# A change to a kernel

A Trainium2 kernel in raw Bass. Each change is traced through the code before it is run; then its result is given, and at the end why.

## The inputs

From the reference program:

~~~python
D_MODEL = 1024
BATCH = 1
SEQ = 512
DEPTH = 4
N_MIXERS = 3
EPS = 1e-6
CHUNK = 128
A_WIDTH = 2 * D_MODEL
A_GROUPS = 8
A_GROUP_DIM = A_WIDTH // A_GROUPS
HEAD_DIM = 128
B_HEADS = D_MODEL // HEAD_DIM
B_PATTERNS = ((128, 1), (512, 4), (2048, 16))
N_B_GROUPS = len(B_PATTERNS)
B_WIDTH = B_HEADS * HEAD_DIM
B_IN_WIDTH = 3 * N_B_GROUPS * B_WIDTH + B_WIDTH
ROPE_DIM = HEAD_DIM // 4
ROPE_THETA = 500000.0
POOL_SIZES = (2, 4, 8, 16)
N_POOL = len(POOL_SIZES)
C_WIDTH = 2 * D_MODEL
C_GROUP = C_WIDTH // N_POOL
N_A = (DEPTH + 2) // 3
N_B = (DEPTH + 1) // 3
N_C = DEPTH // 3
DEPTH_2 = 2
CHUNK_2 = 64
Q_BLOCK = 128
RMS_EPS = 1e-6
LN_EPS = 1e-5
ROPE_FRACTION = 4
DIFF_HEADS = D_MODEL // 256
DIFF_HEAD_DIM = 64
DIFF_WIDTH = DIFF_HEADS * 2 * DIFF_HEAD_DIM
CONV_CHANNELS = D_MODEL - DIFF_WIDTH
CONV_WIDTH = 31
SSM_CHANNELS = D_MODEL // 4
SSM_GROUP = 16
SSM_GROUPS = SSM_CHANNELS // SSM_GROUP
SSM_STATE = 64
DT_MIN = 1e-3
DT_MAX = 1e-1
MLA_V_DIM = 128
def setup_inputs(seed=0):
    out = dict(first_inputs(seed))
    for name, value in second_inputs(seed + 1).items():
        if name != "x":
            out[name + "_2"] = value
    return out
def setup_inputs(seed=0):
    import zlib
    import numpy as np
    out = dict(_drawn_inputs(seed))
    spreads = {}
    factors = {'b_q_gain': 4.858,
     'b_k_gain': 4.257,
     'l0_mix_post_2': 4.047,
     'l0_lambda_q1_2': 8.0,
     'l0_subln_2': 4.998,
     'l0_conv_ln_g_2': 5.233,
     'l0_conv_ln_b_2': 4.889,
     'l0_ffn_pre_2': 3.865,
     'l0_ffn_post_2': 5.583,
     'l1_mix_pre_2': 4.817,
     'l1_mix_post_2': 22.075,
     'l1_a_re_2': 64.0,
     'l1_a_im_2': 22.632,
     'l1_log_dt_2': 25.36,
     'l1_b_re_2': 29.488,
     'l1_b_im_2': 34.072,
     'l1_c_re_2': 29.472,
     'l1_c_im_2': 32.184,
     'l1_b_glu_2': 64.0,
     'l1_q_norm_2': 8.0,
     'l1_kv_norm_2': 6.965,
     'l1_ffn_pre_2': 14.516,
     'l1_ffn_post_2': 31.478}
    for name, (base, spread) in spreads.items():
        noise = np.random.default_rng([zlib.crc32(name.encode()), seed]).standard_normal(out[name].shape)
        drawn = base * np.exp(spread * noise) if base else spread * noise
        out[name] = __import__('jax').numpy.asarray(drawn.astype(out[name].dtype))
    for name, factor in factors.items():
        out[name] = (out[name] * factor).astype(out[name].dtype)
    return out
~~~

## The kernel

This version passes the check below. Parts that the changes do not touch are left out, as marked.

~~~python
import math
from contextlib import ExitStack
import numpy as np
import concourse.bass as bass
from concourse import mybir
from concourse.alu_op_type import AluOpType as ALU
ACT = mybir.ActivationFunctionType
AXIS = mybir.AxisListType
F32 = mybir.dt.float32
F32R = mybir.dt.float32r
I32 = mybir.dt.int32
P = 128
T = 512
D = 1024
KD = D // P
NBLK = T // P
# ... lines 17 to 30 left out
DIFF_HEADS, DIFF_DIM = 4, 64
CONV_TILES, CONV_WIDTH = 4, 31
SSM_TILES = 8
# ... lines 34 to 108 left out
def build(nc, stream, x_in, params_in, const_in, tables_in, ssm_in, x_out):
# ... lines 110 to 115 left out
    with ctx:
        x = sb("x", [P, KD, T])
        h_high = sb("h_high", [P, KD, T], F32R)
        h_low = sb("h_low", [P, KD, T], F32R)
        y_high = sb("y_high", [P, KD, T], F32R)
        y_low = sb("y_low", [P, KD, T], F32R)
# ... lines 122 to 126 left out
        table = sb("table", [P, 2176])
        root = sb("root", [P, T])
        rstd = sb("rstd", [P, T])
        full = sb("full", [P, 2, T])
        sq = sb("sq", [P, T])
        ssq = sb("ssq", [P, T])
# ... lines 133 to 138 left out
        ps = ctx.enter_context(nc.psum_tensor("ps", [P, 8, T], F32))
# ... lines 140 to 148 left out
        def par(name, i=0, n=1):
            return params[:, COLUMNS[name] + i:COLUMNS[name] + i + n]
# ... lines 151 to 163 left out
        y_high_done, y_low_done = sem("y_high_done"), sem("y_low_done")
# ... lines 165 to 196 left out
        o_e_done, o_lin, o_squared, o_sums, o_roots = sem("o_e_done"), sem("o_lin"), sem("o_squared"), sem("o_sums"), sem("o_roots")
        o_rstds, o_normed, o_n_high, o_n_low = sem("o_rstds"), sem("o_normed"), sem("o_n_high"), sem("o_n_low")
        o_rot, o_turned, o_cosed, o_roped = sem("o_rot"), sem("o_turned"), sem("o_cosed"), sem("o_roped")
        o_bu, o_ssm, o_cy, o_taken = sem("o_bu"), sem("o_ssm"), sem("o_cy"), sem("o_taken")
        o_z_high, o_z_low, o_sig, o_gated, o_small = sem("o_z_high"), sem("o_z_low"), sem("o_sig"), sem("o_gated"), sem("o_small")
# ... lines 202 to 219 left out
        def product(pe, u, bank, high, low, ready=None, tiles=KD, mid=None, begun=0):
# ... lines 221 to 296 left out
        def half_root(act, r, hf):
            nc.scalar.activation(norm_spare, con("eps"), ACT.Sqrt)
            act.wait_ge(norm_added, 2 * r + hf + 1)
            nc.scalar.activation(norm_roots[:, 2 * hf:2 * hf + 2], norm_sums_col[:, 2 * hf:2 * hf + 2], ACT.Sqrt,
                                 scale=1.0 / D, bias=con("eps")).then_inc(root_done, 1)
# ... lines 302 to 337 left out
        def low_of(dve, name, k):
            xk, gain, high, low = h_tile(name, k)
# ... lines 340 to 347 left out
        def half_low(dve, name, k, hf):
            xk, gain, high, low = h_tile(name, k)
# ... lines 350 to 360 left out
        def out_product(pe, o, first, y_base, tiles=KD, r=None, last=False, following=None):
# ... lines 362 to 379 left out
        def out_take(dve, o, first, target, fresh=False, r=None, classes=False, last=False, following=None):
            def body(loop, at):
                per = 4 if loop is not None else 0
                for j in range(4):
# ... lines 384 to 393 left out
                    elif classes:
                        ins = nc.vector.tensor_tensor(by_class(tile), by_class(tile), grouped(bank), ALU.add)
                    else:
                        ins = nc.vector.tensor_tensor(tile, tile, bank, ALU.add)
# ... lines 398 to 417 left out
        def a_tensor(pe, a, t, first, o, y_base, r, last=False, following=None):
# ... lines 419 to 464 left out
        def a_scalar(act, a, t, first, o, y_base, r, last=False, following=None):
# ... lines 466 to 498 left out
        def a_vector_part(dve, name, a, t, first, o, y_base, r, last=False, following=None):
# ... lines 500 to 522 left out
            for half in range(2):
                start = first + 16 + 24 * half
                with dve.Fori(0, 4) as i:
                    for j in range(2):
# ... lines 527 to 539 left out
                        bias = a_bs[:, bass.ds(i + 4 * half, 1)].to_broadcast([P, NBLK, P])
# ... lines 541 to 601 left out
        def b_tensor(pe, t, first, o, y_base, r, last=False, following=None):
# ... lines 603 to 637 left out
            for i in range(2):
# ... lines 639 to 644 left out
                for j, u in B_SLOTS:
                    unit = b_unit(first, i, j, u)
                    tile, s, tr, pv, kn = b_steps(j, u)
# ... lines 648 to 730 left out
        def b_scalar(act, first, o, y_base, r, last=False, following=None):
            norm_root(act, R_PRE["b"])
            for i in range(2):
                for n in range(len(B_TAIL) * i, 4 * B_PATTERNS):
                    split_high(act, Unit(first + n + AHEAD, i, B_HALF))
                for j, u in B_SLOTS:
                    unit = b_unit(first, i, j, u)
                    tile, s, tr, pv, kn = b_steps(j, u)
                    if b_split_unit(first, i, j, u) is not None:
                        split_high(act, b_split_unit(first, i, j, u) + AHEAD)
                    if unit is not None:
                        n = B_TILES * j + u
                        if j < BH:
# ... lines 744 to 752 left out
                            nc.scalar.activation(b_tile(j, u), ps[:, n % 2], ACT.Copy,
                                                 scale=gain).then_inc(b_gained, 1)
# ... lines 755 to 790 left out
        def b_vector(dve, first, o, y_base, r, last=False, following=None):
# ... lines 792 to 796 left out
            for i in range(2):
# ... lines 798 to 805 left out
                def gate(m):
# ... lines 807 to 813 left out
                def low(m):
                    n = BH * i + m
                    dve.wait_ge(y_high_done, y_base + n + 1)
                    nc.vector.tensor_tensor(y_low[:, n], full[:, m % 2], y_high[:, n].bitcast(F32),
                                            ALU.subtract).then_inc(y_low_done, 1)
# ... lines 819 to 825 left out
                for j, u in B_SLOTS:
                    unit = b_unit(first, i, j, u)
                    tile, s, tr, pv, kn = b_steps(j, u)
# ... lines 829 to 934 left out
        def tail_tensor(pe, name, o, first, y_base, tiles=KD, begun=0, banks=(6, 7, 6, 7)):
# ... lines 936 to 1004 left out
        def tail_scalar(act, name, o, first, target, split=0):
# ... lines 1006 to 1010 left out
            def square(q):
# ... lines 1012 to 1044 left out
        def tail_vector(dve, name, o, first, target, fresh, split=0, banks=(6, 7, 6, 7)):
# ... lines 1046 to 1058 left out
            def scale(k, hf):
# ... lines 1060 to 1070 left out
            def step(k, hf):
# ... lines 1072 to 1184 left out
        def c_scalar(act, first, o, y_base, r, following=None):
# ... lines 1186 to 1215 left out
        def c_vector(dve, first, o, y_base, following=None):
# ... lines 1217 to 1290 left out
        def f_tensor(pe, f, t, first, o, y_base, r, last=False):
# ... lines 1292 to 1315 left out
        def f_scalar(act, f, first, o, y_base, r, last=False):
# ... lines 1317 to 1340 left out
        def f_vector(dve, f, first, o, y_base, r, last=False):
# ... lines 1342 to 1378 left out
        E_END_SLOT, E_SUM_SLOT, E_HEAD_SLOT = (27, 35, 43, 47), (28, 36, 45, 48), (29, 37, 46, 49)
# ... lines 1380 to 1440 left out
        def e_tensor(pe, t, first, o, y_base, r, last=False):
# ... lines 1442 to 1457 left out
            for slot in range(E_SLOTS):
# ... lines 1459 to 1513 left out
                if s is not None:
# ... lines 1515 to 1526 left out
                    for c in range(2):
                        rows = slice(c * DIFF_DIM, (c + 1) * DIFF_DIM)
# ... lines 1529 to 1554 left out
                summed, norm = e_in(E_SUM_SLOT, slot), e_in(E_HEAD_SLOT, slot)
# ... lines 1556 to 1589 left out
        def e_scalar(act, first, o, y_base, r, last=False):
# ... lines 1591 to 1595 left out
            for slot in range(E_SLOTS):
# ... lines 1597 to 1612 left out
                summed, norm = e_in(E_SUM_SLOT, slot), e_in(E_HEAD_SLOT, slot)
                if tr is not None:
# ... lines 1615 to 1618 left out
                    nc.scalar.activation(e_wt[:, 0:width], ps[:, 6, 0:width], ACT.Copy).then_inc(e_wt_copied, 1)
                if s is not None:
# ... lines 1621 to 1623 left out
                    for c in range(2):
                        nc.scalar.activation(e_p[:, s % 2, c, 0:width], ps[:, 2 + 2 * (s % 2) + c, 0:width], ACT.Exp,
                                             bias=e_neg[:, s % 2, c:c + 1], scale=DIFF_DIM ** -0.5,
                                             accum_out=e_sum[:, h, b, c:c + 1]).then_inc(e_exp, 1)
                if end is not None:
# ... lines 1629 to 1631 left out
                    nc.scalar.activation(sq[:], ps[:, 7], ACT.Square).then_inc(e_o_copied, 1)
                    if end > 0:
                        act.wait_ge(e_y_full, E_Y_HEAD[end - 1] + 1)
                    nc.scalar.activation(e_osb, ps[:, 7], ACT.Copy).then_inc(e_o_copied, 1)
                if slot == E_NORM:
                    act.wait_ge(e_ln_rstd, 1)
                    nc.scalar.activation(e_lroot, e_larg, ACT.Sqrt, scale=1.0 / (CONV_TILES * P),
                                         bias=con("ln_eps")).then_inc(e_ln_root, 1)
# ... lines 1640 to 1644 left out
                if slot + 2 in E_DIAGONALS:
                    m, j0, j1 = E_DIAGONALS[slot + 2]
                    for j in range(j0, j1):
# ... lines 1648 to 1650 left out
                        nc.scalar.activation(e_diag[:, n % E_RING], ident, ACT.Copy,
                                             scale=par("dw_w", 31 * m + j)).then_inc(e_tapped, 1)
                if slot == 28:
                    act.wait_ge(e_added, E_PART)
                    nc.scalar.activation(e_acc[:, 2], ps[:, e_tap_bank(2)], ACT.Identity, bias=par("dw_b", 2)).then_inc(e_joined, 1)
                if slot == 41:
                    split_high(act, Unit(first + len(E_PLAN) + AHEAD))
                if slot == 45:
                    for m in range(CONV_TILES):
# ... lines 1660 to 1662 left out
                        nc.scalar.activation(e_prod[:, m % 2], e_acc[:, m], ACT.Square).then_inc(e_ln_squared, 1)
            for m in range(CONV_TILES):
                k = E_Y_CONV + m
                act.wait_ge(e_ln_scaled, m + 1)
                act.wait_ge(y_low_done, y_base + k - 1)
                nc.scalar.activation(full[:, k % 2], e_acc[:, m], ACT.Silu, scale=par("ln_g", m),
                                     bias=par("ln_b", m)).then_inc(e_y_full, 1)
                high(k)
            tail_scalar(act, "e", o, first + len(E_PLAN), e_yacc, split=1)
        def e_vector(dve, first, o, y_base, r, last=False):
            dve.wait_ge(table_loaded, 16 * (TABLED.index("e") + 1))
            def low(k):
                dve.wait_ge(y_high_done, y_base + k + 1)
                nc.vector.tensor_tensor(y_low[:, k], full[:, k % 2], y_high[:, k].bitcast(F32),
                                        ALU.subtract).then_inc(y_low_done, 1)
# ... lines 1678 to 1686 left out
            nc.vector.tensor_tensor(e_lsum[:, 0:1], e_lam[:, 1:2], e_lam[:, 0:1], ALU.subtract).then_inc(e_lam_done, 1)
            dve.wait_ge(e_lam_done, 3)
            nc.vector.tensor_scalar(e_neglam, e_lsum[:, 0:1], -LAM_INIT, None, op0=ALU.add).then_inc(e_lam_done, 1)
            for slot in range(E_SLOTS):
# ... lines 1691 to 1695 left out
                summed, norm, kept = e_in(E_SUM_SLOT, slot), e_in(E_HEAD_SLOT, slot), e_in(E_HEAD_SLOT, slot - 1)
# ... lines 1697 to 1712 left out
                if norm is not None:
                    dve.wait_ge(e_sub_root, norm + 1)
# ... lines 1715 to 1733 left out
                if n is not None:
# ... lines 1735 to 1738 left out
                    nc.vector.tensor_tensor(ssq[:], ps[:, n % 2], table[:, T:2 * T], ALU.mult).then_inc(e_turned, 1)
                    dve.wait_ge(e_turned, n + 1)
                    dve.wait_ge(e_cosed, n + 1)
                    nc.vector.tensor_tensor(e_qk[:, n], e_qk[:, n], ssq[:], ALU.add).then_inc(e_qk_done, 1)
# ... lines 1743 to 1808 left out
                if norm is not None:
                    k = E_Y_HEAD[norm]
                    dve.wait_ge(e_sub_spread, norm + 1)
                    dve.wait_ge(e_o_copied, 2 * norm + 2)
                    if k >= 2:
                        dve.wait_ge(y_low_done, y_base + k - 1)
                    nc.vector.scalar_tensor_tensor(out=full[:, k % 2], in0=e_osb, scalar=par("subln"),
                                                   in1=ps[:, e_sub_bank(norm)], op0=ALU.mult, op1=ALU.mult).then_inc(e_y_full, 1)
                if slot == 41:
                    split_low(dve, Unit(first + len(E_PLAN) + AHEAD))
            low(E_Y_HEAD[3])
            for m in range(CONV_TILES):
                low(E_Y_CONV + m)
            tail_vector(dve, "e", o, first + len(E_PLAN), e_yacc, True, split=1, banks=E_OUT_BANKS)
        def e_gpsimd(pool):
            pool.wait_ge(table_loaded, 16 * (TABLED.index("e") + 1))
            for slot in range(E_SLOTS):
                n = e_rot_tile(slot)
                if n is not None:
# ... lines 1828 to 1863 stand in the diff
        o_kn = view(0, MLA_HEADS, T)
        o_yacc = view(0, KD, T)
        o_v = view(3072, NBLK, O_WIDE)
# ... lines 1867 to 1869 left out
        o_us = view(9728, 2, T)
        o_e = view(10752, 2, 2, T)
        o_sg = o_e[:, 0]
        o_wt = work[:, 0:T]
        o_b = work[:, 512:1024].rearrange("p (g c s) -> p g c s", g=2, c=2)
        o_c = work[:, 1024:1536].rearrange("p (c j h) -> p c j h", c=2, j=SSM_TILES)
        o_tmp = work[:, 0:512]
        o_t = work[:, 1536:2048]
        o_ea = work[:, 2048:2304].rearrange("p (c j n) -> p c j n", c=2, j=SSM_TILES)
        o_eb = work[:, 1536:2048].rearrange("p (c j n) -> p c j n", c=2, j=SSM_TILES)
        o_made = view(5120, 5, 2, T)
        o_kept = nc.dram_tensor("o_turns", (SSM_TILES, P, 2 * T), F32, kind="Internal").ap()
        o_p = table[:, 2 * T:4 * T].rearrange("p (s t) -> p s t", s=2)
        o_a, o_s, o_w = root, rstd, ssq
        o_r = o_p[:, 0]
# ... lines 1885 to 1890 stand in the diff
        o_c8 = [view(12464 + 8 * n, 8) for n in range(10)]
        LN2_1, LN2_2 = 0.693359375, float(np.log(2.0)) - 0.693359375
        O_SOFT = 3
        O_STORED = 16 * (SSM_TILES - 2)
        O_EVENTS = o_events()
        TURN = 2 * np.pi
        TURN_1 = 6.28125
        TURN_2 = float(np.round((TURN - TURN_1) * 2 ** 18) / 2 ** 18)
        TURN_3 = TURN - TURN_1 - TURN_2
        ROUND = 1.5 * 2 ** 23
        def o_step(n):
            s, w, t, v = (m if 0 <= m < O_BLOCKS else None for m in (n, n - 1, n - 2, n - 3))
            end = v // NBLK if v is not None and v % NBLK == NBLK - 1 else None
            return s, w, t, v, end
# ... lines 1905 to 1911 stand in the diff
            return 7 if h < 2 or h % 2 else 0
        def o_score_bank(n):
            return 1 if n % 2 else 5
# ... lines 1915 to 1921 stand in the diff
                nc.tensor.matmul(bank, wh, h_low[:, k], start=False, stop=False)
                return nc.tensor.matmul(bank, wl, h_high[:, k], start=False, stop=stop)
# ... lines 1924 to 1926 left out
            for event, n in O_EVENTS:
                if event == "head":
                    head_tensor(pe, "f0", "o", first, (0, 1, 2, 3))
                if event == "u":
                    wait_lin(n)
                    product(pe, Unit(first + n), ps[:, o_bank(n)], h_high, h_low)
                if event == "bu":
                    if n == 0:
                        pe.wait_ge(o_us_scaled, 2)
                        pe.wait_ge(o_lin, 4)
                        pe.wait_ge(ssm_loaded, 16)
                    else:
                        pe.wait_ge(o_ssm, O_SSM * (n - 1) + O_BANKS)
                    rows = slice(32 * (n % 4), 32 * (n % 4) + 32)
                    for c in range(2):
                        mm = nc.tensor.matmul(ps[:, 2 + c], o_b[rows, n // 4, c], o_us[rows, n // 4], start=True,
                                              stop=True, tile_position=(32 * (n % 4), 0))
                    mm.then_inc(o_bu, 1)
                if event == "cy":
                    m = n
                    pe.wait_ge(o_ssm, O_SSM * (m + 1))
                    if m == 0:
                        pe.wait_ge(o_c_done, 6)
# ... lines 1950 to 1957 stand in the diff
                    pe.wait_ge(o_squared, 1 if n == 0 else 3)
                    tiles = (0,) if n == 0 else (1, 2)
# ... lines 1960 to 1964 left out
                if event == "norm":
# ... lines 1966 to 1996 left out
                if event == "uq":
# ... lines 1998 to 2008 left out
                    pe.wait_ge(o_lin, O_Q_LIN[n] + 3)
                    turn(n + 1, ps[:, o_turn_bank(n)], o_q[:, n % 2, 2])
                if event == "step":
                    s, w, tr, v, end = o_step(n)
                    if v is not None:
                        h, b = divmod(v, NBLK)
                        pe.wait_ge(o_wt_copied, v + 1)
                        if b == 0 and h > 0 and h != 2:
                            pe.wait_ge(y_low_done, y_base + O_Y_HEAD[max(h - 2, 0)] + 1)
# ... lines 2018 to 2031 left out
                    if s is not None:
                        h, b = divmod(s, NBLK)
                        q = o_q[:, h // 2 % 2]
                        pe.wait_ge(o_roped, h // 2 + 2)
# ... lines 2036 to 2042 stand in the diff
                        bank = ps[:, o_score_bank(s), 0:(b + 1) * P]
                        nc.tensor.matmul(bank, q[:, h % 2, b * P:(b + 1) * P], o_kn[:, h, 0:(b + 1) * P], start=True, stop=False)
                        nc.tensor.matmul(bank, q[rows, 2, b * P:(b + 1) * P], o_kr[rows, 0:(b + 1) * P], start=False,
                                         stop=True).then_inc(o_scores, 1)
# ... lines 2047 to 2053 stand in the diff
                        mm.then_inc(o_small if m < 1 else units_done, 1)
            tail_tensor(pe, "o", o, first + O_OUT, y_base)
        def o_scalar(act, first, o, y_base, r, last=False):
            def copy(target, lin_n, wait, width=T):
                act.wait_ge(*wait)
                nc.scalar.activation(target, ps[:, o_bank(lin_n), 0:width], ACT.Copy).then_inc(o_lin, 1)
            act.dma_start(work[:, 512:1536], ssm_in).then_inc(ssm_loaded, 16)
            lin_small = 0
            for event, n in O_EVENTS:
                if event == "head":
                    act.wait_ge(o_e_moved, O_STORED)
                    norm_root(act, R_PRE["o"])
                    for m in range(4):
# ... lines 2067 to 2073 left out
                        if m >= 2:
                            nc.scalar.activation(o_kn[:, m - 2], ps[:, o_bank(m)], ACT.Square).then_inc(o_squared, 1)
                        copy((o_us[:, 0], o_us[:, 1], o_lat[:, 0], o_lat[:, 1])[m], m, (units_done, u.count(1)))
                    split_high(act, Unit(first + 3 + AHEAD))
                if event == "u":
# ... lines 2079 to 2081 left out
                    if n == 4:
                        nc.scalar.activation(o_kn[:, n - 2], ps[:, o_bank(n)], ACT.Square).then_inc(o_squared, 1)
# ... lines 2084 to 2087 left out
                if event == "norm":
                    act.wait_ge(units_done, first + 6)
                    for m in range(3):
                        act.wait_ge(o_normed, m + 1)
                        nc.scalar.activation(h_high[:, (2, 0, 1)[m]], o_lat[:, m], ACT.Copy).then_inc(o_n_high, 1)
# ... lines 2093 to 2116 left out
                if event == "step":
                    s, w, tr, v, end = o_step(n)
                    if tr is not None:
# ... lines 2120 to 2123 left out
                        nc.scalar.activation(o_wt[:, 0:width], ps[:, 6, 0:width], ACT.Copy).then_inc(o_wt_copied, 1)
                    if end is not None:
                        act.wait_ge(o_pv, v + 1)
                        nc.scalar.activation(y_high[:, O_Y_HEAD[end]], ps[:, o_pv_bank(end)], ACT.Copy).then_inc(y_high_done, 1)
                    if w is not None:
# ... lines 2129 to 2131 left out
                        nc.scalar.activation(p, p, ACT.Copy, scale=o_inv[w % 2]).then_inc(o_scaled, 1)
                    if s is not None:
                        width = (s % NBLK + 1) * P
# ... lines 2135 to 2158 stand in the diff
            def step(ins):
                ins.then_inc(o_prep, 1)
                prepared[0] += 1
                dve.wait_ge(o_prep, prepared[0])
            def tt(out, a, b, op):
                step(nc.vector.tensor_tensor(out, a, b, op))
            def ts(out, a, s1, op0, s2=None, op1=None):
                if op1 is None:
                    step(nc.vector.tensor_scalar(out, a, s1, None, op0=op0))
                else:
                    step(nc.vector.tensor_scalar(out, a, s1, s2, op0=op0, op1=op1))
            def stt(out, a, s, b, op0, op1):
                step(nc.vector.scalar_tensor_tensor(out=out, in0=a, scalar=s, in1=b, op0=op0, op1=op1))
# ... lines 2172 to 2226 left out
        def o_vector(dve, first, o, y_base, r, last=False):
            def low(k, value):
                dve.wait_ge(y_high_done, y_base + k + 1)
                nc.vector.tensor_tensor(y_low[:, k], value, y_high[:, k].bitcast(F32), ALU.subtract).then_inc(y_low_done, 1)
            def rope(n, bank, tile):
                dve.wait_ge(o_rot, n + 1)
                nc.vector.tensor_tensor(o_t, bank, table[:, T:2 * T], ALU.mult).then_inc(o_turned, 1)
                nc.vector.tensor_tensor(tile, tile, table[:, 0:T], ALU.mult).then_inc(o_cosed, 1)
                dve.wait_ge(o_turned, n + 1)
                dve.wait_ge(o_cosed, n + 1)
                nc.vector.tensor_tensor(tile, tile, o_t, ALU.add).then_inc(o_roped, 1)
                dve.wait_ge(o_roped, n + 1)
            dve.wait_ge(table_loaded, 16 * (TABLED.index("o") + 1))
            def prepare_c():
# ... lines 2241 to 2243 left out
                w1, w2 = (o_w[:, 256 * c:256 * c + 256].rearrange("p (j h) -> p j h", j=SSM_TILES) for c in range(2))
                nc.vector.tensor_tensor(w1, o_c[:, 0], fi, ALU.mult).then_inc(o_c_done, 1)
                nc.vector.tensor_tensor(w2, o_c[:, 1], fi, ALU.mult).then_inc(o_c_done, 1)
                dve.wait_ge(o_c_done, 2)
                nc.vector.tensor_tensor(o_c[:, 0], o_c[:, 0], fr, ALU.mult).then_inc(o_c_done, 1)
                nc.vector.tensor_tensor(o_c[:, 1], o_c[:, 1], fr, ALU.mult).then_inc(o_c_done, 1)
                dve.wait_ge(o_c_done, 4)
                nc.vector.tensor_tensor(o_c[:, 0], o_c[:, 0], w2, ALU.subtract).then_inc(o_c_done, 1)
                nc.vector.scalar_tensor_tensor(out=o_c[:, 1], in0=o_c[:, 1], scalar=-1.0, in1=w1, op0=ALU.mult,
                                               op1=ALU.subtract).then_inc(o_c_done, 1)
                dve.wait_ge(o_c_done, 6)
            def op(j, out, a, b, op, wait):
                if O_SSM * j + wait > 0:
                    dve.wait_ge(o_ssm, O_SSM * j + wait)
                nc.vector.tensor_tensor(out, a, b, op).then_inc(o_ssm, 1)
            def state(start, end):
                for n in range(start, end):
# ... lines 2261 to 2266 stand in the diff
                        if j < 2:
                            dve.wait_ge(o_e_done, 2 * SSM_TILES)
                        else:
                            dve.wait_ge(o_e_moved, O_STORED + 16 * (j - 1))
                        op(j, o_a[:], cos, b_re, ALU.mult, 0)
                    if n == 1:
                        op(j, o_t, sin, b_im, ALU.mult, 0)
                    if n == 2:
                        op(j, o_a[:], o_a[:], o_t, ALU.add, 2)
                    if n == 3:
                        op(j, o_s[:], cos, b_im, ALU.mult, 0)
                    if n == 4:
                        op(j, o_t, sin, b_re, ALU.mult, 3)
                    if n == 5:
                        op(j, o_s[:], o_s[:], o_t, ALU.subtract, 5)
                    if n == 6:
                        nc.vector.tensor_tensor_scan(o_a[:], mag, o_a[:], 0.0, ALU.mult, ALU.add).then_inc(o_ssm, 1)
                    if n == 7:
# ... lines 2285 to 2301 stand in the diff
                    dve.wait_ge(o_scaled, n - 1)
                nc.vector.reciprocal(o_inv[n % 2], o_sum[n % 2]).then_inc(o_inverse, 1)
# ... lines 2304 to 2309 stand in the diff
                    dve.wait_ge(late_kept, S_NO["o"] + 1)
                    for m in range(2):
                        dve.wait_ge(o_lin, m + 1)
                        nc.vector.tensor_tensor(o_us[:, m], o_us[:, m], o_r, ALU.mult).then_inc(o_us_scaled, 1)
                    split_low(dve, Unit(first + 3 + AHEAD))
# ... lines 2315 to 2325 stand in the diff
                        prepare_c()
                if event == "sum":
                    dve.wait_ge(o_sums, n + 1)
# ... lines 2329 to 2332 left out
                if event == "norm":
                    dve.wait_ge(o_lin, 6)
                    nc.vector.tensor_tensor(o_kr, o_kr, o_r, ALU.mult).then_inc(o_us_scaled, 1)
                    def latent_low(m):
                        dve.wait_ge(o_n_high, m + 1)
                        nc.vector.tensor_tensor(h_low[:, (2, 0, 1)[m]], o_lat[:, m], h_high[:, (2, 0, 1)[m]].bitcast(F32),
                                                ALU.subtract).then_inc(o_n_low, 1)
                    for m in range(3):
                        dve.wait_ge(o_spread, 1 if m == 0 else 2)
                        gain = par("kv_norm") if m == 0 else par("q_norm", m - 1)
# ... lines 2343 to 2346 left out
                            latent_low(m - 1)
                    latent_low(2)
                    rope(0, ps[:, 7], o_kr)
# ... lines 2350 to 2356 stand in the diff
                    if step is not None:
                        inverse(step)
                    step = s
# ... lines 2360 to 2370 left out
                    if end is not None:
                        low(O_Y_HEAD[end], ps[:, o_pv_bank(end)])
                if event == "take":
# ... lines 2374 to 2391 stand in the diff
            def tt(out, a, b, op):
                nc.gpsimd.tensor_tensor(out, a, b, op).then_inc(o_small_done, 1)
# ... lines 2394 to 2397 left out
            for tab, size, power in ((o_eb, EB, 0), (o_ea, EA, 5)):
# ... lines 2399 to 2403 left out
                while n < size:
                    shape = [P, SSM_TILES, n]
                    cos = o_cos[:, 8 * power:8 * power + 8].unsqueeze(2).to_broadcast(shape)
                    sin = o_sin[:, 8 * power:8 * power + 8].unsqueeze(2).to_broadcast(shape)
# ... lines 2408 to 2417 left out
            for j in range(SSM_TILES):
# ... lines 2419 to 2426 left out
                for out, first, second, op in ((e_cos, (a_cos, b_cos_), (a_sin, b_sin_), ALU.subtract),
# ... lines 2428 to 2431 left out
                    pool.wait_ge(o_e_done, 2 * j + (1 if op == ALU.subtract else 2))
                if j >= 2:
                    pool.dma_start(o_kept[j], target.rearrange("p c t -> p (c t)")).then_inc(o_e_moved, 16)
        def o_gpsimd(pool):
            for j in range(2, SSM_TILES):
                pool.wait_ge(o_e_moved, O_STORED + 16 * (j - 2))
                pool.wait_ge(o_ssm, O_SSM * (j - 1))
# ... lines 2439 to 2458 left out
        def _(act):
# ... lines 2460 to 2463 left out
            if TABLED:
                act.dma_start(table[:], tables_in[TABLE_OF[TABLED[0]]]).then_inc(table_loaded, 16)
# ... lines 2466 to 2473 left out
            for n, name in enumerate(names):
# ... lines 2475 to 2489 left out
                if name in TABLED[:-1]:
                    act.dma_start(table[:], tables_in[TABLE_OF[TABLED[TABLED.index(name) + 1]]]).then_inc(table_loaded, 16)
# ... lines 2492 to 2580 left out
def stream_e(w_in, w_out):
    def conv(m):
        return [unit_rows(w_in, 12 + m), unit_rows(w_in, 16 + m)]
    def head(h):
# ... lines 2585 to 2596 left out
def stream_o(w_in, w_uq, w_ukv, w_glu, w_out):
    u, cq, ckv, kr = w_in[:, :256], w_in[:, 256:512], w_in[:, 512:640], w_in[:, 640:704]
    units = [unit_rows(u, 0), unit_rows(u, 1), unit_rows(ckv, 0), unit_rows(cq, 0), unit_rows(cq, 1),
             unit_rows(np.concatenate([kr, kr], axis=1), 0)]
    kv = w_ukv.reshape(P, MLA_HEADS, 2, P)
    for part in range(2):
        n = np.zeros((P, UNIT), np.float32)
# ... lines 2604 to 2606 left out
    for g in range(MLA_HEADS // 2):
        n = np.zeros((P, 2, T), np.float32)
        for k in range(2):
            n[:, k, :2 * P] = q[k, :, 2 * g:2 * g + 2, :P].reshape(P, -1)
            n[:, k, 2 * P:3 * P] = q[k, :, 2 * g:2 * g + 2, P:].reshape(P, -1)
        units.append(n.reshape(P, UNIT))
# ... lines 2613 to 2619 stand in the diff
    u = np.zeros((P, UNIT), np.float32)
    u[:, :k * P] = w[:, m * P:(m + 1) * P].reshape(k, P, P).transpose(1, 0, 2).reshape(P, k * P)
    return u
# ... lines 2623 to 2625 left out
def stream_a(w_in, w_out):
    wu, wv, wz = w_in[:, :A_WIDTH], w_in[:, A_WIDTH:2 * A_WIDTH], w_in[:, 2 * A_WIDTH:]
    units = [unit_wide(wv, 2 * kk, T * c) for c in range(4) for kk in range(4)]
    for half in range(2):
        for m in range(8 * half, 8 * half + 8):
            units += [unit_rows(wu, m), unit_rows(wz, m)]
        units += [unit_rows(w_out[half * D:(half + 1) * D], m) for m in range(KD)]
    return units
def columns(v):
    return np.asarray(v).reshape(-1, P).T
def rotary_table(half, block, theta, order=None):
# ... lines 2637 to 2642 left out
    for b in range(0, P, block):
        for h in range(2):
            rows = slice(b + h * half, b + (h + 1) * half)
# ... lines 2646 to 2658 left out
    return np.where(np.concatenate(blocks, axis=1), 0.0, MASKED).astype(np.float32)
# ... lines 2660 to 2678 left out
def lay_out(v):
# ... lines 2680 to 2705 left out
    rows = [v[f"l0_lambda_{n}_2"] for n in ("q1", "k1", "q2", "k2")]
    put("lambda", np.broadcast_to(np.concatenate(rows)[None], (P, 4 * DIFF_DIM)))
    tables = np.zeros((5, P, 2176), np.float32)
    for j, at in ((0, 0), (1, 2)):
# ... lines 2710 to 2736 left out
~~~

## The check

Each version is built for the chip and then run in the instruction-level simulator with its race detector on. The run must end, and the outputs must be finite and agree with the reference within bounds. A version can fail by a data race, a semaphore race, a deadlock, NaN or inf, wrong values, a read of memory that it has not written, or a refusal by the build. The simulator fills memory that was never written with NaN and refuses most reads of bytes that still belong to an earlier tile.

## Change 1, to the kernel above

~~~diff
--- before.py
+++ after.py
@@ -1828,36 +1828,42 @@
                     pool.wait_ge(e_rot, n + 1)
                     pool.wait_ge(e_taken, 3)
                     nc.gpsimd.tensor_tensor(e_qk[:, n], e_qk[:, n], table[:, 0:T], ALU.mult).then_inc(e_cosed, 1)
-        O_SSM, O_BANKS, O_PER_STEP = 12, 5, 4
+        O_SSM, O_BANKS, O_PER_STEP = 14, 5, 5
         O_STEPS = NBLK * MLA_HEADS + 3
         def o_events():
-            out = [("head", 0), ("bu", 0), ("state", 8), ("u", 4), ("bu", 1), ("state", 12), ("sum", 0),
-                   ("cy", 0), ("state", 20), ("u", 5), ("bu", 2), ("state", 24), ("cy", 1), ("sum", 1), ("norm", 0),
-                   ("state", 32), ("kn", 0), ("v", 0), ("bu", 3), ("uq", 0), ("state", 36), ("uq", 1), ("cy", 2)]
-            at, next_bu, next_cy, taken = 3 * O_SSM, 4, 3, 0
+            out = [("head", 0), ("bu", 0), ("state", 8), ("u", 4), ("bu", 1), ("state", 14), ("u", 5), ("sum", 0), ("sum", 1),
+                   ("cy", 0), ("state", 22), ("norm", 0), ("bu", 2), ("state", 28), ("kn", 0), ("v", 0), ("cy", 1),
+                   ("state", 36), ("uq", 0), ("bu", 3)]
+            at, settled, next_bu, next_cy, taken = 36, 36, 4, 2, 0
+            gelu = []
             for n in range(O_STEPS):
                 out += [("step", n)]
-                if next_bu < SSM_TILES and at >= O_SSM * (next_bu - 1) + O_BANKS:
+                if gelu and n > 2 * NBLK:
+                    out += [gelu.pop(0)]
+                if next_bu < SSM_TILES and settled >= O_SSM * (next_bu - 1) + O_BANKS:
                     out += [("bu", next_bu)]
                     next_bu += 1
-                if next_cy < SSM_TILES and at >= O_SSM * (next_cy + 1):
+                if next_cy < SSM_TILES and settled >= O_SSM * (next_cy + 1):
                     out += [("cy", next_cy)]
                     next_cy += 1
                     if next_cy % 4 == 0:
                         out += [("take", taken)]
+                        gelu += [("square", taken), ("tanh", taken), ("z", taken)] + ([("glu", 0), ("gate", 0)] if taken == 1 else [])
                         taken += 1
+                settled = at
                 if n > 0 and at < O_SSM * SSM_TILES:
                     at = min(at + O_PER_STEP, O_SSM * SSM_TILES)
                     out += [("state", at)]
+                if n == 0:
+                    out += [("uq", 1)]
                 if n == 2 * NBLK - 1:
                     out += [("uq", 2)]
-                if n == O_BLOCKS:
-                    out += [("gelu", 0)]
-            return out[:-1] + [("glu", 0), out[-1], ("gate", 0)]
+            assert out[-1] == ("step", O_STEPS - 1)
+            return out
         O_IN, O_KN, O_VN, O_UQ, O_GLU, O_OUT = 0, 6, 7, 8, 11, 12
         O_BLOCKS = NBLK * MLA_HEADS
         O_WIDE = MLA_HEADS * P
-        O_Y_HEAD, O_Y_SSM = (0, 1, 2, 3, 4, 5), 6
+        O_Y_HEAD, O_Y_SSM = (0, 1, 2, 3, 4, 7), 5
         O_Q_LIN = (20, 23, 26)
         POWERS, EA, EB = 9, 16, 32
         assert 2 ** POWERS == T and EA * EB == T
@@ -1885,6 +1891,9 @@
         o_col = table[:, 4 * T:4 * T + 24]
         o_max = o_col[:, 0:1]
         o_neg, o_sum, o_inv = ([o_col[:, 2 * n + q:2 * n + q + 1] for q in range(2)] for n in range(1, 4))
+        o_half_b = table[:, 4 * T + 24:4 * T + 26]
+        o_cube = [table[:, m * T:(m + 1) * T] for m in range(2)]
+        o_x = ((full[:, 0], full[:, 1]), (sq[:], ssq[:]))
         o_roots2, o_rstds2 = ([o_col[:, 8 + 8 * n + 4 * q:12 + 8 * n + 4 * q] for q in range(2)] for n in range(2))
         o_mag, o_f, o_sin, o_cos = small[:, 0:8], small[:, 8:24], small[:, 24:96], small[:, 96:168]
         o_x72, o_k72 = view(12320, 72), view(12392, 72)
@@ -1905,7 +1914,7 @@
         def o_bank(n):
             if 2 <= n <= 3:
                 return n
-            return n % 2 if n < O_Q_LIN[2] else 0
+            return n % 2 if n < O_Q_LIN[1] else 0
         def o_turn_bank(n):
             return o_bank(O_Q_LIN[n] + 3) if n < 2 else 0
         def o_pv_bank(h):
@@ -1915,7 +1924,7 @@
         def o_tensor(pe, t, first, o, y_base, r, last=False):
             def wait_lin(n):
                 if n >= 2:
-                    pe.wait_ge(o_lin, n - 1 if n < O_Q_LIN[2] else n)
+                    pe.wait_ge(o_lin, n - 1 if n < O_Q_LIN[1] else n)
             def three(bank, slot, cols, k, start, stop):
                 wh, wl = w_high[:, slot, cols:cols + P], w_low[:, slot, cols:cols + P]
                 nc.tensor.matmul(bank, wh, h_high[:, k], start=start, stop=False)
@@ -1950,8 +1959,8 @@
                     if m == 4:
                         pe.wait_ge(o_taken, 1)
                     out = ps[32 * (m % 4):32 * (m % 4) + 32, 4]
-                    for c, product_of in enumerate((full[:, 0], full[:, 1], sq[:], o_w[:])):
-                        mm = nc.tensor.matmul(out, o_c[:, c // 2, m], product_of, start=c == 0, stop=c == 3,
+                    for c in range(2):
+                        mm = nc.tensor.matmul(out, o_c[:, c, m], o_x[m % 2][c], start=c == 0, stop=c == 1,
                                               tile_position=(0, 32 * (m % 4)))
                     mm.then_inc(o_cy, 1)
                 if event == "sum":
@@ -2036,7 +2045,7 @@
                         if s == 0:
                             pe.wait_ge(o_normed, 3)
                         elif s == 1:
-                            pe.wait_ge(o_lin, O_Q_LIN[2])
+                            pe.wait_ge(o_lin, O_Q_LIN[1])
                         else:
                             pe.wait_ge(o_exp, s - 1)
                         rows = slice(64 * (h % 2), 64 * (h % 2) + 64)
@@ -2047,7 +2056,8 @@
                 if event == "glu":
                     u = Unit(first + O_GLU)
                     pe.wait_ge(weights_low, u.count(1))
-                    pe.wait_ge(o_z_low, 2)
+                    pe.wait_ge(o_z_low, 6)
+                    pe.wait_ge(o_ssm, O_SSM * SSM_TILES)
                     for m in range(2):
                         for k in range(2):
                             mm = three(ps[:, 2 + m], u.slot, k * 256 + m * P, 3 + k, k == 0, k == 1)
@@ -2135,24 +2145,27 @@
                         act.wait_ge(o_soft, O_SOFT * (s + 1))
                         nc.scalar.activation(o_p[:, s % 2, 0:width], ps[:, o_score_bank(s), 0:width], ACT.Exp,
                                              bias=o_neg[s % 2], scale=192 ** -0.5, accum_out=o_sum[s % 2]).then_inc(o_exp, 1)
-                if event == "gelu":
-                    for m in range(2):
-                        act.wait_ge(o_taken, m + 1)
-                        nc.scalar.activation(o_us[:, m], o_us[:, m], ACT.Gelu_apprx_tanh).then_inc(o_z_high, 1)
-                    for m in range(2):
-                        act.wait_ge(o_z_high, m + 1)
-                        nc.scalar.activation(h_high[:, 3 + m], o_us[:, m], ACT.Copy).then_inc(o_z_high, 1)
+                if event == "square":
+                    act.wait_ge(o_taken, n + 1)
+                    nc.scalar.activation(o_cube[n], o_us[:, n], ACT.Square, scale=math.sqrt(0.044715)).then_inc(o_z_high, 1)
+                if event == "tanh":
+                    act.wait_ge(o_z_low, 3 * n + 1)
+                    nc.scalar.activation(o_cube[n], o_cube[n], ACT.Tanh, scale=math.sqrt(2 / math.pi)).then_inc(o_z_high, 1)
+                if event == "z":
+                    act.wait_ge(o_z_low, 3 * n + 2)
+                    nc.scalar.activation(h_high[:, 3 + n], o_us[:, n], ACT.Copy, scale=0.5).then_inc(o_z_high, 1)
                 if event == "glu":
                     u = Unit(first + O_GLU)
                     split_high(act, u + AHEAD)
                     act.wait_ge(units_done, u.count(1))
                     act.wait_ge(o_ssm, O_SSM * SSM_TILES)
                     for m in range(2):
-                        nc.scalar.activation(o_sg[:, m], ps[:, 2 + m], ACT.Sigmoid, bias=par("glu_b", m)).then_inc(o_sig, 1)
+                        nc.scalar.activation(o_sg[:, m], ps[:, 2 + m], ACT.Tanh, bias=o_half_b[:, m:m + 1],
+                                             scale=0.5).then_inc(o_sig, 1)
                 if event == "gate":
                     for m in range(2):
                         act.wait_ge(o_gated, m + 1)
-                        nc.scalar.activation(y_high[:, O_Y_SSM + m], full[:, m], ACT.Copy).then_inc(y_high_done, 1)
+                        nc.scalar.activation(y_high[:, O_Y_SSM + m], full[:, m], ACT.Copy, scale=0.25).then_inc(y_high_done, 1)
             tail_scalar(act, "o", o, first + O_OUT, o_yacc)
         prepared = [0]
         def o_prepare(dve, part):
@@ -2261,6 +2274,7 @@
                     j, n = divmod(n, O_SSM)
                     cos, sin = o_e[:, j % 2, 0], o_e[:, j % 2, 1]
                     b_re, b_im = ps[:, 2], ps[:, 3]
+                    x_re, x_im = o_x[j % 2]
                     mag = o_mag[:, j:j + 1].to_broadcast([P, T])
                     if n == 0:
                         dve.wait_ge(o_bu, j + 1)
@@ -2285,17 +2299,19 @@
                         dve.wait_ge(o_ssm, O_SSM * j + 6)
                         nc.vector.tensor_tensor_scan(o_s[:], mag, o_s[:], 0.0, ALU.mult, ALU.add).then_inc(o_ssm, 1)
                     if n == 8:
-                        if j > 0:
-                            dve.wait_ge(o_cy, j)
-                        op(j, full[:, 0], cos, o_a[:], ALU.mult, 7)
+                        if j > 1:
+                            dve.wait_ge(o_cy, j - 1)
+                        op(j, x_re, cos, o_a[:], ALU.mult, 7)
                     if n == 9:
-                        dve.wait_ge(o_ssm, O_SSM * j + 8)
-                        nc.vector.scalar_tensor_tensor(out=full[:, 1], in0=sin, scalar=-1.0, in1=o_s[:], op0=ALU.mult,
-                                                       op1=ALU.mult).then_inc(o_ssm, 1)
+                        op(j, o_t, sin, o_s[:], ALU.mult, 8)
                     if n == 10:
-                        op(j, sq[:], sin, o_a[:], ALU.mult, 8)
+                        op(j, x_re, x_re, o_t, ALU.subtract, 10)
                     if n == 11:
-                        op(j, o_w[:], cos, o_s[:], ALU.mult, 8)
+                        op(j, x_im, cos, o_s[:], ALU.mult, 8)
+                    if n == 12:
+                        op(j, o_t, sin, o_a[:], ALU.mult, 11)
+                    if n == 13:
+                        op(j, x_im, x_im, o_t, ALU.add, 13)
             def inverse(n):
                 dve.wait_ge(o_exp, n + 1)
                 if n >= 2:
@@ -2304,6 +2320,7 @@
             at, step = 0, None
             for event, n in O_EVENTS:
                 if event == "head":
+                    nc.vector.tensor_scalar(o_half_b, par("glu_b", 0, 2), 0.5, None, op0=ALU.mult)
                     norm_rstd(dve, R_PRE["o"])
                     for m in range(2):
                         split_low(dve, Unit(first + m + 1 + AHEAD))
@@ -2315,11 +2332,11 @@
                 if event == "u":
                     split_low(dve, Unit(first + n + AHEAD))
                 if event == "state":
-                    state(at, at + 2)
+                    state(at, min(at + 2, n))
                     if step is not None:
                         inverse(step)
                         step = None
-                    state(at + 2, n)
+                    state(min(at + 2, n), n)
                     at = n
                     dve.wait_ge(o_ssm, at)
                     if n == 8:
@@ -2350,7 +2367,7 @@
                 if event in ("kn", "v", "uq", "glu"):
                     split_low(dve, Unit(first + {"kn": O_KN, "v": O_VN, "uq": O_UQ, "glu": O_GLU}[event] + n + AHEAD))
                 if event == "uq":
-                    assert at % O_SSM not in (2, 5)
+                    assert at % O_SSM not in (2, 5, 10, 13)
                     rope(n + 1, ps[:, o_turn_bank(n)], o_q[:, n % 2, 2])
                 if event == "step":
                     s, w, tr, v, end = o_step(n)
@@ -2374,18 +2391,31 @@
                     dve.wait_ge(o_cy, 4 * n + 4)
                     nc.vector.scalar_tensor_tensor(out=o_us[:, n], in0=o_us[:, n], scalar=par("d_skip", n), in1=ps[:, 4],
                                                    op0=ALU.mult, op1=ALU.add).then_inc(o_taken, 1)
-                if event == "gelu":
-                    for m in range(2):
-                        dve.wait_ge(o_z_high, m + 3)
-                        nc.vector.tensor_tensor(h_low[:, 3 + m], o_us[:, m], h_high[:, 3 + m].bitcast(F32),
-                                                ALU.subtract).then_inc(o_z_low, 1)
+                if event == "square":
+                    dve.wait_ge(o_z_high, 3 * n + 1)
+                    nc.vector.scalar_tensor_tensor(out=o_cube[n], in0=o_cube[n], scalar=1.0, in1=o_us[:, n], op0=ALU.add,
+                                                   op1=ALU.mult).then_inc(o_z_low, 1)
+                if event == "tanh":
+                    dve.wait_ge(o_z_high, 3 * n + 2)
+                    nc.vector.scalar_tensor_tensor(out=o_us[:, n], in0=o_cube[n], scalar=1.0, in1=o_us[:, n], op0=ALU.add,
+                                                   op1=ALU.mult).then_inc(o_z_low, 1)
+                if event == "z":
+                    dve.wait_ge(o_z_high, 3 * n + 3)
+                    nc.vector.scalar_tensor_tensor(out=h_low[:, 3 + n], in0=o_us[:, n], scalar=0.5,
+                                                   in1=h_high[:, 3 + n].bitcast(F32), op0=ALU.mult,
+                                                   op1=ALU.subtract).then_inc(o_z_low, 1)
                 if event == "gate":
                     for m in range(2):
                         dve.wait_ge(o_sig, m + 1)
                         dve.wait_ge(o_cy, SSM_TILES)
-                        nc.vector.tensor_tensor(full[:, m], o_us[:, m], o_sg[:, m], ALU.mult).then_inc(o_gated, 1)
+                        nc.vector.scalar_tensor_tensor(out=full[:, m], in0=o_sg[:, m], scalar=1.0, in1=o_us[:, m], op0=ALU.add,
+                                                       op1=ALU.mult).then_inc(o_gated, 1)
                     for m in range(2):
-                        low(O_Y_SSM + m, full[:, m])
+                        k = O_Y_SSM + m
+                        dve.wait_ge(y_high_done, y_base + k + 1)
+                        nc.vector.scalar_tensor_tensor(out=y_low[:, k], in0=full[:, m], scalar=0.25,
+                                                       in1=y_high[:, k].bitcast(F32), op0=ALU.mult,
+                                                       op1=ALU.subtract).then_inc(y_low_done, 1)
             tail_vector(dve, "o", o, first + O_OUT, o_yacc, True)
         def o_tables(pool):
             done = [0]
@@ -2613,7 +2643,7 @@
     glu = np.zeros((P, UNIT), np.float32)
     glu[:, :512] = w_glu.reshape(2, P, 256).transpose(1, 0, 2).reshape(P, 512)
     units.append(glu)
-    rows = np.concatenate([w_out[256:], w_out[:256]])
+    rows = np.concatenate([w_out[256:896], w_out[:256], w_out[896:]])
     return units + [unit_rows(rows, m) for m in range(KD)]
 def unit_rows(w, m):
     k = w.shape[0] // P
~~~

### Trace

1. Hunks in order.
- Constants: O_SSM 12 to 14, O_PER_STEP 4 to 5, and a new event list. The SSM output moves to y tiles 5 and 6, head 5 to tile 7.
- New views: `o_half_b` (table columns 2072:2074), `o_cube` (table 0:1024), and `o_x`, pairs over full and sq/ssq.
- `o_bank` and `wait_lin` switch at linear 23 instead of 26; score 1 waits for `o_lin` 23.
- cy uses two matmuls instead of four.
- glu waits for `o_z_low` 6 and all of `o_ssm`.
- ACT and DVE: gelu and sigmoid are rebuilt from Square and Tanh.
- DVE state gets steps 8 to 13; `state` gets min bounds; the rope assertion widens.
- The w_out rows are permuted.

2. Event list by hand, with 24 blocks, 27 steps and 112 state operations. The header ends at 36 with bu 0..3 and cy 0,1 issued. The steps then give:
- n=1: state 41; n=2: 46; n=3: 51
- n=4: cy2, 56
- n=5: bu4, 61
- n=6: cy3, take0, 66
- n=7: bu5, 71, uq2
- n=8: 76
- n=9: square0, cy4, 81
- n=10: tanh0, bu6, 86
- n=11: z0, 91
- n=12: cy5, 96
- n=13: bu7, 101
- n=15: cy6, 111
- n=16: 112
- n=18: cy7, take1
- n=19..23: square1, tanh1, z1, glu, gate

At n=26 only the step is appended, so the assertion on `out[-1]` holds.

3. Does a state range outrun its bu? Tile 4 starts at 56 (state 61, after bu4), tile 5 at 70 (71, after bu5 at the same n), tile 6 at 84 (86, after bu6), tile 7 at 98 (101, after bu7). In the header, state 36 enters tile 2 after bu2, and bu3 waits for 33. Banks 2 and 3 are last read by operation 4, and bu waits for `O_SSM*(n-1)+5`. No hang and no early overwrite.

4. State arithmetic.
- Op 8 waits for 7, the first scan. Op 9 writes o_t after 8, the second scan. Op 10 waits for 10, so both inputs have landed.
- Op 11 reads o_s after 8. Op 12 overwrites o_t after 11, when op 10 has read it. Op 13 waits for 13. The next tile's op 0 waits for `14*j`.
- x_re = cos·a − sin·s and x_im = cos·s + sin·a. They meet `o_c[:, 0]` and `o_c[:, 1]`, as the old four products did.

5. Double buffer. Tile j's op 8 waits for `o_cy` j-1, when cy(j-2) has read that pair.
- Tile 2 (index 36, n=1) needs cy0. Tile 3 (50, n=3) needs cy1, issued in the header. Tile 4 (64, n=6) needs cy2 from n=4.
- Tile 5 (78, n=9) needs cy3 from n=6. Tile 6 (92, n=12) needs cy4 from n=9. Tile 7 (106, n=15) needs cy5 from n=12.
- ssq also holds prepare_c's w1/w2, but `dve.wait_ge(o_c_done, 6)` ends that in tile 0. The first pair-1 write is index 22.

6. Does rope destroy a live o_t? The norm comes at 22 (remainder 8), uq0 and uq1 at 36 (8), uq2 at 71 (1). o_t is live only at 2, 5, 10 and 13. The `dve.wait_ge(o_ssm, at)` before each settles earlier reads. At the norm, root and rstd hold tile 1's scans, and the printed norm and rope lines do not write them.

7. Is `o_cube` written while the rope table is still needed? square0 waits only for `o_taken` 1, signalled at n=6, before the rope at n=7. That wait alone does not order it. However, ACT first passes step 9, which has `act.wait_ge(o_soft, O_SOFT * (s + 1))`, and DVE works through step 9 only after `rope(3)`. The rope itself waits for `o_roped`. Step 9 closes it for both halves.

8. Bank 0 now holds lins 20 and 22, turn(1), and lins 23 onward. turn(1) waits for `o_lin` 23, so lin 22 has been copied. lin 23 could overwrite the turn result, but PE runs step 0 first, with `pe.wait_ge(o_roped, h // 2 + 2)` = 2, so the rope has read it. Bank 1's last linear is 21, and score 1 waits for 23 copies. lin n waits for n copies from 23 on, which suits one bank.

9. Gelu. Square gives 0.044715x², then (·+1)x, then tanh(√(2/π)·), then (·+1)x = 2·gelu in o_us. High is the rounded 0.5·o_us, and low is 0.5·o_us minus high. `o_z_high` and `o_z_low` rise by three per tile, and waits 3n+1, 3n+2, 3n+3 and the final 6 match. tanh(0.5g+0.5b) plus 1 is 2·sigmoid, so full is four times the gate and 0.25 restores it. All operands are SBUF fp32 or float32r, or PSUM reads by ACT.

10. `o_half_b` carries no increment. It is DVE's write after `table_loaded`. ACT reads it after `o_ssm` 112, from much later DVE instructions. The Trainium skill's GPSIMD/VectorE/ScalarE queue text (PSUM page) calls those queues strict FIFO, and a held or drained DVE operation starts after the earlier one empties. Many waited operations lie between. Columns 2072:2074 lie past `o_col` (2048:2072) and inside 2176.

11. Y order. Heads 0..4 end at n=6, 10, 14, 18, 22; the gate at 23 gives 5 and 6; head 5 ends at 26 and gives 7. The y_high_done counts agree on both engines. w_out rows 256:896 are five heads, then 0:256, then 896:. Bank 7 for head 5 waits for `O_Y_HEAD[3]+1`, which is still right.

12. Deadlock around glu? PE's glu at n=22 waits for z_low 6, made at n=21. ACT's glu waits for PE, and DVE's gate for `o_sig`. ACT's step 23 needs inverse(22), which DVE issues at the top of step 23, before the gate. The chain advances.

13. Removed ordering, first place. sum0 and sum1 now run back to back on PE. Formerly cy1's wait for `o_ssm` 24 stood between them, after DVE's sum 0. If both sums share a bank, an ACT or DVE read of sum 0 could meet PE's write. Their banks and remaining waits are left out.

14. Second place. The tail follows head 5 directly, where glu's wait for `o_z_low` used to order it after every bank 7 read. Tail banks are 6,7,6,7. If unit 0 in bank 6 takes all eight y tiles first, tile 7's waits cover bank 7. An order that opens bank 7 early would not be covered. The lines of `tail_tensor` are left out.

15. Weighing. Every printed count, bank and formula agrees. The riskiest new access is the write of `o_cube` over the rope table, closed by step 9's `o_soft` wait. What remains is the two unseen orderings of steps 13 and 14, either of which would be a PSUM race. The forecast is a pass, with a data race as the alternative.

Verdict before the run: it passes the check (chance of passing: 66 in 100).

### Result

The version passed the check. It also gave the right result on a Trainium2 chip.

## Why change 1 passed

A near version deadlocked:

~~~text
DeadlockException: Deadlock detected!
simulate(): machine quiescent with 27 timeline(s) still parked — deadlock:
  core 0 I-19552: parked on SemWait { wait: SyncWait { sync_type: semaphore, id: 131, ant_name: Some("y_low_done"), wait_mode: sem_ge_imm, wait_value: Some(92), wait_reg: None }, receive_overhead_ns: 29 }
  core 0 I-21548: parked on SemWait { wait: SyncWait { sync_type: semaphore, id: 118, ant_name: Some("norm_squared"), wait_mode: sem_ge_imm, wait_value: Some(82), wait_reg: None }, receive_overhead_ns: 35 }
[cut]
~~~

From that version to this one:

~~~diff
--- before.py
+++ after.py
@@ -1829,9 +1829,9 @@
                     pool.wait_ge(e_taken, 3)
                     nc.gpsimd.tensor_tensor(e_qk[:, n], e_qk[:, n], table[:, 0:T], ALU.mult).then_inc(e_cosed, 1)
-        O_SSM, O_BANKS, O_PER_STEP = 14, 5, 4
+        O_SSM, O_BANKS, O_PER_STEP = 14, 5, 5
         O_STEPS = NBLK * MLA_HEADS + 3
         def o_events():
             out = [("head", 0), ("bu", 0), ("state", 8), ("u", 4), ("bu", 1), ("state", 14), ("u", 5), ("sum", 0), ("sum", 1),
-                   ("cy", 0), ("state", 22), ("norm", 0), ("bu", 2), ("state", 28), ("kn", 0), ("cy", 1), ("v", 0),
+                   ("cy", 0), ("state", 22), ("norm", 0), ("bu", 2), ("state", 28), ("kn", 0), ("v", 0), ("cy", 1),
                    ("state", 36), ("uq", 0), ("bu", 3)]
             at, settled, next_bu, next_cy, taken = 36, 36, 4, 2, 0
@@ -1855,9 +1855,9 @@
                     at = min(at + O_PER_STEP, O_SSM * SSM_TILES)
                     out += [("state", at)]
-                if n == 1:
+                if n == 0:
                     out += [("uq", 1)]
                 if n == 2 * NBLK - 1:
                     out += [("uq", 2)]
-            assert not gelu and out[-1] == ("step", O_STEPS - 1) or out[-2] == ("step", O_STEPS - 1), out
+            assert out[-1] == ("step", O_STEPS - 1)
             return out
         O_IN, O_KN, O_VN, O_UQ, O_GLU, O_OUT = 0, 6, 7, 8, 11, 12
@@ -2333,9 +2333,9 @@
                     split_low(dve, Unit(first + n + AHEAD))
                 if event == "state":
-                    state(at, at + 2)
+                    state(at, min(at + 2, n))
                     if step is not None:
                         inverse(step)
                         step = None
-                    state(at + 2, n)
+                    state(min(at + 2, n), n)
                     at = n
                     dve.wait_ge(o_ssm, at)
~~~

It most easily breaks where the SSM gate meets the last head. y tiles are counted, not named: DVE's `low` waits for `y_high_done` at `y_base + k + 1`. With `O_Y_HEAD` ending in 7 and `O_Y_SSM` 5, the gate must precede step 26.

With `O_PER_STEP` 5, state 112 falls at n=16, cy7 at n=18 and the gate at n=23. Head 5 ends at n=26. `assert out[-1] == ("step", O_STEPS - 1)` enforces that the final step comes last.

With 4, state 112 falls at n=19, cy7 at n=21, and square, tanh, z, glu and gate at 22 to 26. The gate follows step 26, which the old assertion's `out[-2]` arm allowed. ACT's head 5 copy then brings `y_high_done` only to `y_base + 6`. DVE's `low(7)` needs `y_base + 8`, and DVE cannot reach its gate, whose `o_gated` ACT needs for the two missing copies. That is a cycle.

The message shows waits on `y_low_done` 92 and `norm_squared` 82. They are likely downstream of it; the DVE and ACT waits lie in the cut part. The rule comes from the code: waits counted as `y_base + k + 1` need the tiles produced in index order on both engines.

The trace in hindsight. The forecast was right. Step 11 decided it: "the gate at 23 gives 5 and 6; head 5 ends at 26 and gives 7", resting on step 2's event table, which recounts correctly. Step 14 has a false premise: the old list, `out[:-1] + [("glu", 0), out[-1], ("gate", 0)]`, already put glu before step 26, so glu's wait for `o_z_low` never ordered PE's tail after head 5's bank 7 reads. No ordering was removed there. The other steps hold. Step 15 ranks the `o_cube` write as the riskiest access and does not single out the gate's place before step 26, where the near version broke. Steps 13 and 14 rested on left-out lines (the sum banks and `tail_tensor`). The race detector's pass settles both doubts for the simulated check. The right result on the chip shows no harm there, but the lines themselves remain unseen.

To carry over. When a change alters the rate or length of an interleaved schedule whose outputs are awaited by a running count, compute the trip of the last producer and check that every engine produces the outputs in index order. Read an assertion's alternatives as cases that can occur.
